# A change to a kernel

A Trainium2 kernel in Tile. Each change is traced through the code before it is run; then its result is given, and at the end why.

## The inputs

From the reference program:

~~~python
D_MODEL = 1024
BATCH = 1
SEQ = 1024
DEPTH = 1
MEM_LEN = 256
NORM_EPS = 1e-6
GDN_HEADS = 8
GDN_DK = 128
GDN_DV = 128
GDN_CONV = 4
GDN_CHUNK = 64
DIFF_HEADS = 8
DIFF_DH = 64
DIFF_Q_BLOCK = 128
MEM_HEADS = 4
MEM_DH = 256
N_BRANCH = 3
GDN_W = GDN_HEADS * GDN_DV
GDN_QKV_W = 2 * GDN_HEADS * GDN_DK + GDN_W
DIFF_W = DIFF_HEADS * 2 * DIFF_DH
MEM_W = MEM_HEADS * MEM_DH
IN_SPLITS = (GDN_QKV_W, GDN_HEADS, GDN_HEADS, GDN_W, DIFF_W, DIFF_W, DIFF_W, DIFF_W, MEM_W, MEM_W, N_BRANCH * D_MODEL)
IN_COLS = sum(IN_SPLITS)
kernel_name = "hybrid_gdn_diffattn_memxattn_gated_merge"
_drawn_inputs = setup_inputs
def setup_inputs(seed: int = 0) -> dict:
    key = jax.random.key(seed)
    ks = jax.random.split(key, 20)
    f32 = jnp.float32
    nrm = lambda k, shape, scale: jax.random.normal(k, shape, f32) * scale
    x = nrm(ks[0], (BATCH, SEQ, D_MODEL), 1.0)
    mem = nrm(ks[1], (BATCH, MEM_LEN, D_MODEL), 1.0)
    pre_norm_w = 1.0 + nrm(ks[2], (DEPTH, D_MODEL), 0.02)
    post_norm_w = 1.0 + nrm(ks[3], (DEPTH, D_MODEL), 0.02)
    w_in = nrm(ks[4], (DEPTH, D_MODEL, IN_COLS), D_MODEL ** -0.5)
    gdn_conv_w = nrm(ks[5], (DEPTH, GDN_CONV, GDN_QKV_W), GDN_CONV ** -0.5)
    gdn_a_log = jnp.log(jax.random.uniform(ks[6], (DEPTH, GDN_HEADS), f32, 1.0, 16.0))
    dt = jnp.exp(jax.random.uniform(ks[7], (DEPTH, GDN_HEADS), f32, math.log(1e-3), math.log(1e-1)))
    gdn_dt_bias = dt + jnp.log(-jnp.expm1(-dt))
    gdn_norm_w = 1.0 + nrm(ks[8], (DEPTH, GDN_DV), 0.02)
    diff_lambda = nrm(ks[9], (DEPTH, 4, DIFF_DH), 0.1)
    diff_norm_w = 1.0 + nrm(ks[10], (DEPTH, 2 * DIFF_DH), 0.02)
    mem_norm_w = 1.0 + nrm(ks[11], (DEPTH, D_MODEL), 0.02)
    w_mem_kv = nrm(ks[12], (DEPTH, D_MODEL, 2 * MEM_W), D_MODEL ** -0.5)
    w_br_gdn = nrm(ks[13], (DEPTH, GDN_W, D_MODEL), GDN_W ** -0.5)
    w_br_diff = nrm(ks[14], (DEPTH, DIFF_W, D_MODEL), DIFF_W ** -0.5)
    w_br_mem = nrm(ks[15], (DEPTH, MEM_W, D_MODEL), MEM_W ** -0.5)
    w_out = nrm(ks[16], (DEPTH, D_MODEL, D_MODEL), D_MODEL ** -0.5)
    return {"x": x, "mem": mem, "pre_norm_w": pre_norm_w, "post_norm_w": post_norm_w, "w_in": w_in, "gdn_conv_w": gdn_conv_w, "gdn_a_log": gdn_a_log, "gdn_dt_bias": gdn_dt_bias, "gdn_norm_w": gdn_norm_w, "diff_lambda": diff_lambda, "diff_norm_w": diff_norm_w, "mem_norm_w": mem_norm_w, "w_mem_kv": w_mem_kv, "w_br_gdn": w_br_gdn, "w_br_diff": w_br_diff, "w_br_mem": w_br_mem, "w_out": w_out}
def setup_inputs(seed=0):
    import zlib
    import numpy as np
    out = dict(_drawn_inputs(seed))
    spreads = {}
    factors = {'post_norm_w': 4.244,
     'gdn_norm_w': 4.863,
     'diff_lambda': 5.746,
     'diff_norm_w': 5.578,
     'mem_norm_w': 8.0}
    for name, (base, spread) in spreads.items():
        noise = np.random.default_rng([zlib.crc32(name.encode()), seed]).standard_normal(out[name].shape)
        drawn = base * np.exp(spread * noise) if base else spread * noise
        out[name] = __import__('jax').numpy.asarray(drawn.astype(out[name].dtype))
    for name, factor in factors.items():
        out[name] = (out[name] * factor).astype(out[name].dtype)
    return out
~~~

## The kernel

This version passes the check below.

~~~python
import math
from contextlib import ExitStack
import concourse.bass as bass
import concourse.tile as tile
from concourse import mybir
from concourse.masks import make_identity
from concourse._compat import with_exitstack
F32 = mybir.dt.float32
F32R = mybir.dt.float32r
AF = mybir.ActivationFunctionType
ALU = mybir.AluOpType
PSUM = bass.MemoryType.PSUM
DRAM = bass.MemoryType.DRAM
P = 128
S = 1024
D = 1024
KT = D // P
NT = S // P
H = 8
MEM = 256
EPS = 1e-6
NEG = -1.0e30
LAM_INIT = 0.8 - 0.6 * math.exp(-0.3 * 0)
C_QKV = 0
C_AB = 3072
C_Z = 3088
C_DQ = C_Z + 1024
C_DK = C_DQ + 1024
C_DV = C_DK + 1024
C_DZ = C_DV + 1024
C_MQ = C_DZ + 1024
C_MZ = C_MQ + 1024
C_G = C_MZ + 1024
def bc(ap, n):
    return ap.unsqueeze(2).to_broadcast([ap.shape[0], ap.shape[1], n])
def bm(ap, m):
    return ap.unsqueeze(1).to_broadcast([ap.shape[0], m, ap.shape[1]])
@with_exitstack
def hybrid_layer_kernel(
    ctx: ExitStack,
    tc: tile.TileContext,
    x, mem, pre_w, post_w, w_in, conv_w, a_log, dt_bias, gdn_w, lam_v, diff_w,
    mem_w, w_kv, w_bg, w_bd, w_bm, w_out, out,
):
    nc = tc.nc
    x, mem, w_in, conv_w, lam_v, w_kv, w_bg, w_bd, w_bm, w_out, out = (
        t[0] for t in (x, mem, w_in, conv_w, lam_v, w_kv, w_bg, w_bd, w_bm, w_out, out)
    )
    def pool(name, bufs=1, space=None):
        kw = {} if space is None else {"space": space}
        return tc.tile_pool(name=name, bufs=bufs, **kw)
    cp = ctx.enter_context(pool("const"))
    hp = ctx.enter_context(pool("hp"))
    yp = ctx.enter_context(pool("yp"))
    op = ctx.enter_context(pool("op"))
    wp = ctx.enter_context(pool("wp"))
    sm = ctx.enter_context(pool("sm"))
    dp = ctx.enter_context(pool("dp", space=DRAM))
    accp = ctx.enter_context(pool("accp", space=PSUM))
    sidp = ctx.enter_context(pool("sidp", space=PSUM))
    uid = [0]
    def nm(s):
        uid[0] += 1
        return f"{s}_{uid[0]}"
    def ot(shape=(P, 8, P), dt=F32):
        return op.tile(list(shape), dt, name=nm("o"), tag="o", bufs=8)
    def qt(shape=(P, S), dt=F32):
        return op.tile(list(shape), dt, name=nm("q"), tag="q", bufs=8)
    def ht():
        return hp.tile([P, D], F32R, name=nm("h"), tag="h", bufs=16)
    def yt(shape=(P, S), dt=F32):
        return yp.tile(list(shape), dt, name=nm("y"), tag="y", bufs=8)
    def acc():
        return accp.tile([P, S], F32, name=nm("acc"), tag="acc", bufs=2)
    def sd():
        return sidp.tile([P, 4, P], F32, name=nm("sd"), tag="sd", bufs=4)
    def small(shape, tag, bufs=2, dt=F32):
        return sm.tile(list(shape), dt, name=nm(tag), tag=tag, bufs=bufs)
    def cst(shape, name, dt=F32):
        return cp.tile(list(shape), dt, name=name, tag=name)
    V, A, G, T = nc.vector, nc.scalar, nc.gpsimd, nc.tensor
    ident = cst([P, P], "ident")
    make_identity(nc, ident)
    tri = cst([P, P], "tri")
    G.memset(tri, 1.0)
    G.affine_select(tri, tri, pattern=[[1, P]], compare_op=ALU.is_ge, fill=0.0, base=0, channel_multiplier=-1)
    mneg = cst([P, P], "mneg")
    G.memset(mneg, 0.0)
    G.affine_select(mneg, mneg, pattern=[[1, P]], compare_op=ALU.is_ge, fill=NEG, base=0, channel_multiplier=-1)
    ones = cst([P, P], "ones")
    G.memset(ones, 1.0)
    mhalf = cst([P, 8], "mhalf")
    G.memset(mhalf, -0.5)
    phalf = cst([P, 8], "phalf")
    G.memset(phalf, 0.5)
    NR = 96 + 8 + 8 + 1 + 1
    xts = [ot((P, D)) for _ in range(NT)]
    for t in range(3):
        nc.sync.dma_start(xts[t], x[t * P:(t + 1) * P, :])
    rows = yt([NR, P])
    nc.sync.dma_start(rows[0:96, :], conv_w.rearrange("j (t p) -> (j t) p", p=P))
    nc.sync.dma_start(rows[96:104, :], pre_w.rearrange("o (t p) -> (o t) p", p=P))
    nc.sync.dma_start(rows[104:112, :], mem_w.rearrange("o (t p) -> (o t) p", p=P))
    nc.sync.dma_start(rows[112:113, :], gdn_w)
    nc.sync.dma_start(rows[113:114, :], diff_w)
    for t in range(3, NT):
        nc.sync.dma_start(xts[t], x[t * P:(t + 1) * P, :])
    cols = cst([P, NR], "cols")
    pr = sd()
    T.transpose(pr[:, 0, :NR], rows, ident[:NR, :NR])
    V.tensor_copy(cols, pr[:, 0, :NR])
    prew = cols[:, 96:104]
    memw = cols[:, 104:112]
    gdnw = cols[:, 112:113]
    dfw = cst([P, 1], "dfw")
    V.tensor_scalar(dfw, cols[:, 113:114], 1.0 - LAM_INIT, None, op0=ALU.mult)
    def rpow(out_, in_, mul, add, half):
        t = small([P, 8], "rp", 4)
        n = in_.shape[-1]
        V.tensor_scalar(t[:, :n], in_, mul, add, op0=ALU.mult, op1=ALU.add)
        G.tensor_tensor(out_, t[:, :n], half[:, :n], op=ALU.pow)
    def wsplit(src):
        shape = list(src.shape)
        raw = wp.tile(shape, F32, name=nm("wr"), tag="wr", bufs=3)
        nc.sync.dma_start(raw, src)
        hi = wp.tile(shape, F32R, name=nm("wh"), tag="wh", bufs=2)
        A.copy(hi, raw)
        lo = wp.tile(shape, F32R, name=nm("wl"), tag="wl", bufs=2)
        V.tensor_tensor(lo, raw, hi.bitcast(F32), op=ALU.subtract)
        return hi, lo
    def wcols(w, j, col, ncol=P):
        return w[j * 512:(j + 1) * 512, col:col + ncol].rearrange("(k p) c -> p k c", p=P)
    threads = []
    def spawn(gen):
        threads.append(gen)
    def tick():
        for g in list(threads):
            if next(g, threads) is threads:
                threads.remove(g)
    def until(cond):
        while not cond():
            tick()
    def flush():
        until(lambda: not threads)
    def pause(n):
        for _ in range(n):
            yield
    def late(n, gen):
        yield from pause(n)
        yield from gen
    def gemm(w, col, hh, hl):
        ps = acc()
        for j in range(2):
            hi, lo = wsplit(wcols(w, j, col))
            for kk in range(4):
                k = 4 * j + kk
                for f in range(2):
                    sl = slice(f * 512, f * 512 + 512)
                    T.matmul(ps[:, sl], lhsT=hi[:, kk], rhs=hh[k][:, sl], start=(k == 0), stop=False)
                    T.matmul(ps[:, sl], lhsT=hi[:, kk], rhs=hl[k][:, sl], start=False, stop=False)
                for f in range(2):
                    sl = slice(f * 512, f * 512 + 512)
                    T.matmul(ps[:, sl], lhsT=lo[:, kk], rhs=hh[k][:, sl], start=False, stop=(k == 7))
                tick()
        return ps
    hh = [ht() for _ in range(KT)]
    hl = [ht() for _ in range(KT)]
    for g4 in range(2):
        xs = []
        for t4 in range(4):
            t = 4 * g4 + t4
            xt = xts[t]
            ss = small([P, 1], "ss", 4)
            A.activation(qt((P, D)), xt, AF.Square, accum_out=ss)
            rs = small([P, 1], "rs", 4)
            rpow(rs, ss, 1.0 / D, EPS, mhalf)
            V.tensor_scalar(xt, xt, rs, None, op0=ALU.mult)
            xs.append(xt)
        for k in range(KT):
            pt = sd()
            for t4 in range(4):
                T.transpose(pt[:, t4], xs[t4][:, k * P:(k + 1) * P], ident)
            sl = slice(g4 * 512, g4 * 512 + 512)
            pf = pt.rearrange("p a b -> p (a b)")
            A.activation(hh[k][:, sl], pf, AF.Copy, scale=prew[:, k:k + 1])
            V.scalar_tensor_tensor(hl[k][:, sl], pf, prew[:, k:k + 1], hh[k][:, sl].bitcast(F32),
                                   op0=ALU.mult, op1=ALU.subtract)
    os = {}
    def channels(n, o, wcol):
        res = qt()
        for b in range(2):
            pt = sd()
            for c4 in range(4):
                T.transpose(pt[:, c4], o[:, 4 * b + c4], ident)
            A.activation(res[:, b * 512:(b + 1) * 512], pt.rearrange("p a b -> p (a b)"), AF.Copy, scale=wcol)
            if b == 0:
                yield
        os[n] = res
    yscr = dp.tile([KT, P, S], F32, name="yscr")
    yh, yl = [], []
    gts = {}
    def zmul(n, zcol, tile_):
        pz = gemm(w_in, zcol + n * P, hh, hl)
        sz = tile_()
        A.activation(sz, pz, AF.Silu)
        until(lambda: n in os)
        V.tensor_tensor(os[n], os[n], sz, op=ALU.mult)
    def gate(bi, n):
        pg = gemm(w_in, C_G + bi * D + n * P, hh, hl)
        gt = xtile()
        A.activation(gt, pg, AF.Sigmoid)
        gts[n] = gt
    def branch(bi, w_b, ahead, beside=None):
        oh, ol = [], []
        for n in range(KT):
            o = os.pop(n)
            hi = yt(dt=F32R)
            A.copy(hi, o)
            lo = ot((P, S), F32R)
            V.tensor_tensor(lo, o, hi.bitcast(F32), op=ALU.subtract)
            oh.append(hi)
            ol.append(lo)
        for n in range(KT):
            if n == 4 and beside:
                spawn(beside())
            for m in range(n + ahead + 1):
                if m < KT and m >= n and m not in gts:
                    gate(bi, m)
            if bi:
                yp_ = xtile()
                nc.sync.dma_start(yp_, yscr[n])
            pb = gemm(w_b, n * P, oh, ol)
            t = gts.pop(n)
            V.tensor_tensor(t, pb, t, op=ALU.mult)
            if bi:
                G.tensor_tensor(t, t, yp_, op=ALU.add)
            if bi < 2:
                nc.sync.dma_start(yscr[n], t)
            else:
                new = (lambda: qt((P, S), F32R)) if n < 4 else ht
                hi, lo = new(), new()
                A.copy(hi, t)
                V.tensor_tensor(lo, t, hi.bitcast(F32), op=ALU.subtract)
                yh.append(hi)
                yl.append(lo)
    with ExitStack() as gx:
        gp = gx.enter_context(pool("gp"))
        def vtile(shape=(P, S), dt=F32):
            return gp.tile(list(shape), dt, name=nm("v"), tag="v", bufs=4)
        def et(shape=(P, 512), dt=F32):
            return gp.tile(list(shape), dt, name=nm("e"), tag="e", bufs=3)
        wab = et((P, KT, 2, 16), F32R)
        raw = et((P, KT, 16))
        nc.sync.dma_start(raw, w_in[:, C_AB:C_AB + 16].rearrange("(k p) c -> p k c", p=P))
        A.copy(wab[:, :, 0], raw)
        V.tensor_tensor(wab[:, :, 1], raw, wab[:, :, 0].bitcast(F32), op=ALU.subtract)
        pab = acc()
        for k in range(KT):
            for f in range(2):
                sl = slice(f * 512, f * 512 + 512)
                w2 = wab[:, k].rearrange("p a b -> p (a b)")
                T.matmul(pab[:32, sl], lhsT=w2, rhs=hh[k][:, sl], start=(k == 0), stop=False)
                T.matmul(pab[:32, sl], lhsT=w2, rhs=hl[k][:, sl], start=False, stop=(k == 7))
        ab = gp.tile([P, NT, 16], F32, name="ab")
        hdt = cst([P, 2, 8], "hdt")
        nc.sync.dma_start(hdt[:, 0], a_log.to_broadcast([P, 8]))
        nc.sync.dma_start(hdt[:, 1], dt_bias.to_broadcast([P, 8]))
        nea = cst([P, 8], "nea")
        def hc(name):
            return gp.tile([P, 8, NT], F32, name=name)
        beta, negG, negeG, eGl, eLG = (hc(n) for n in ("beta", "negG", "negeG", "eGl", "eLG"))
        gscr = dp.tile([64, P], F32, name="gscr")
        ready = set()
        def decays():
            abT = vtile((32, S))
            A.copy(abT, pab[:32])
            yield
            pt = sd()
            pv = pt.rearrange("p a b -> p (a b)")[:, :256].rearrange("p (c e) -> p c e", e=32)
            for c in range(NT):
                T.transpose(pv[:, c], abT[:, c * P:(c + 1) * P], ident[:32, :32])
            ab0 = et((P, NT, 16))
            A.copy(ab0, pv[:, :, 0:16])
            V.tensor_tensor(ab, pv[:, :, 16:32], ab0, op=ALU.add)
            A.activation(nea, hdt[:, 0], AF.Exp)
            V.tensor_scalar(nea, nea, -1.0, None, op0=ALU.mult)
            yield
            scratch = et((P, 6, 8, NT))
            gg, xa, e, s, u, acc_s = (scratch[:, n] for n in range(6))
            aT = ab[:, :, 0:8].rearrange("p c h -> p h c")
            bT = ab[:, :, 8:16].rearrange("p c h -> p h c")
            A.activation(beta, bT, AF.Exp, scale=-1.0)
            V.tensor_scalar(beta, beta, 1.0, None, op0=ALU.add)
            V.reciprocal(beta, beta)
            V.tensor_tensor(xa, aT, bc(hdt[:, 1], NT), op=ALU.add)
            V.tensor_scalar(e, xa, -1.0, None, op0=ALU.mult)
            V.tensor_tensor(e, e, xa, op=ALU.min)
            A.activation(e, e, AF.Exp)
            V.tensor_scalar(u, e, 2.0, None, op0=ALU.add)
            V.reciprocal(u, u)
            V.tensor_tensor(s, e, u, op=ALU.mult)
            V.tensor_tensor(u, s, s, op=ALU.mult)
            V.tensor_scalar(acc_s, u, 1.0 / 19, 1.0 / 17, op0=ALU.mult, op1=ALU.add)
            for n in (15, 13, 11, 9, 7, 5, 3, 1):
                V.tensor_tensor(acc_s, acc_s, u, op=ALU.mult)
                V.tensor_scalar(acc_s, acc_s, 1.0 / n, None, op0=ALU.add)
            V.tensor_tensor(acc_s, acc_s, s, op=ALU.mult)
            V.tensor_scalar(xa, xa, 0.0, None, op0=ALU.max)
            V.tensor_scalar(acc_s, acc_s, 2.0, None, op0=ALU.mult)
            V.tensor_tensor(xa, xa, acc_s, op=ALU.add)
            V.tensor_tensor(gg, xa, bc(nea, NT), op=ALU.mult)
            gflat = gg.rearrange("p h c -> p (h c)")
            yield from pause(4)
            pg = sd()
            T.matmul(pg[:, 0, :64], lhsT=tri, rhs=gflat, start=True, stop=True)
            T.matmul(pg[:, 1, :64], lhsT=ones, rhs=gflat, start=True, stop=True)
            T.matmul(pg[:64, 2, :], lhsT=gflat, rhs=tri, start=True, stop=True)
            f64 = lambda t: t.rearrange("p h c -> p (h c)")
            V.tensor_scalar(f64(negG), pg[:, 0, :64], -1.0, None, op0=ALU.mult)
            A.activation(f64(negeG), pg[:, 0, :64], AF.Exp)
            A.activation(f64(eGl), pg[:, 1, :64], AF.Exp)
            V.tensor_scalar(negeG, negeG, -1.0, None, op0=ALU.mult)
            V.tensor_tensor(f64(eLG), pg[:, 1, :64], f64(negG), op=ALU.add)
            A.activation(eLG, eLG, AF.Exp)
            gT = et((64, P))
            A.copy(gT, pg[:64, 2, :])
            nc.sync.dma_start(gscr, gT)
            ready.add("decays")
        spawn(decays())
        def conv_head(col, tile_):
            t = (col - C_QKV) // P
            ps = gemm(w_in, col, hh, hl)
            a = tile_((P, S))
            wj = lambda j: cols[:, j * 24 + t:j * 24 + t + 1]
            A.activation(a, ps, AF.Copy, scale=wj(3))
            for s_ in (1, 2, 3):
                V.scalar_tensor_tensor(a[:, s_:], ps[:, :S - s_], wj(3 - s_), a[:, s_:],
                                       op0=ALU.mult, op1=ALU.add)
            A.activation(a, a, AF.Silu)
            return a
        fj, nk = hc("fj"), hc("nk")
        lscr = [dp.tile([4, 4, 8, 32, 32], F32, name=nm("lscr")) for _ in range(2)]
        xscr = [dp.tile([2, 4, 4, 8, 32, 32], F32, name=nm("xscr")) for _ in range(2)]
        def transposed(src, b, ps):
            for c4 in range(4):
                c = 4 * b + c4
                T.transpose(ps[:, c4], src[:, c * P:(c + 1) * P], ident)
        def squares(src, ss):
            for b in range(2):
                ps = sd()
                transposed(src, b, ps)
                sq = et((P, 4, P))
                A.activation(sq, ps, AF.Square)
                V.tensor_reduce(ss[:, 4 * b:4 * b + 4], sq, axis=mybir.AxisListType.X, op=ALU.add)
                yield
        def decay(h, gm):
            nc.sync.dma_start(gm, gscr[8 * h:8 * h + 8, :].rearrange("c i -> (c i)").partition_broadcast(P))
            yield from pause(2)
            V.tensor_tensor(gm, gm, bm(mneg, 8), op=ALU.add)
            yield from pause(1)
            for c in range(8):
                A.activation(gm[:, c], gm[:, c], AF.Exp, bias=negG[:, h, c:c + 1])
        def chunk_products(b, dst, kT, rt, gm, diag=None):
            pl = sd()
            for c4 in range(4):
                cs = slice((4 * b + c4) * P, (4 * b + c4 + 1) * P)
                T.matmul(pl[:, c4], lhsT=kT[:, cs], rhs=rt[:, cs], start=True, stop=True)
            bs = slice(4 * b, 4 * b + 4)
            V.tensor_tensor(dst[:, bs], pl, gm[:, bs], op=ALU.mult)
            if diag is not None:
                tmp = et((P, 4, P))
                V.tensor_tensor(tmp, pl, bm(ident, 4), op=ALU.mult)
                V.tensor_reduce(diag[:, bs], tmp, axis=mybir.AxisListType.X, op=ALU.add)
        kT, LTs, XT, vs, qs = {}, {}, {}, {}, {}
        pre = {}
        def key(h):
            kT[h] = conv_head(C_QKV + 1024 + h * P, yt)
            spawn(key_side(h))
        def key_side(h):
            while "decays" not in ready:
                yield
            yield from pause(3)
            L = LTs[h] = ot()
            yield from decay(h, L)
            ssk = small([P, 8], "ssk")
            for b in range(2):
                chunk_products(b, L, kT[h], kT[h], L, ssk)
                yield
            V.tensor_scalar(fj[:, h], ssk, EPS, None, op0=ALU.add)
            V.reciprocal(fj[:, h], fj[:, h])
            V.tensor_tensor(fj[:, h], fj[:, h], beta[:, h], op=ALU.mult)
            G.tensor_tensor(L, L, bc(fj[:, h], P), op=ALU.mult)
            rpow(nk[:, h], ssk, 1.0, EPS, phalf)
            yield
            for b in range(4):
                sl = slice(32 * b, 32 * b + 32)
                nc.sync.dma_start(lscr[h // 4][b, h % 4].rearrange("c j i -> j c i"), L[sl, :, sl])
            ready.add(("key", h))
        def inverses(g):
            while not all(("key", 4 * g + h4) in ready for h4 in range(4)):
                yield
            nb = qt((P, 32, 32))
            xb = qt((P, 32, 32))
            yield
            nc.sync.dma_start(nb, lscr[g].rearrange("b h c j i -> (b h c) j i"))
            G.memset(xb, 0.0)
            G.memset(xb.rearrange("p i c -> p (i c)")[:, 0:1024:33], 1.0)
            tmp = yt((P, 256))
            yield from pause(2)
            for j in range(31):
                m, n = 31 - j, j + 1
                tv = tmp[:, :m * n].rearrange("p (i c) -> p i c", c=n)
                V.tensor_tensor(tv, bc(nb[:, j, j + 1:32], n), bm(xb[:, j, 0:n], m), op=ALU.mult)
                V.tensor_tensor(xb[:, j + 1:32, 0:n], xb[:, j + 1:32, 0:n], tv, op=ALU.subtract)
                if 5 < j < 26 or j % 2:
                    yield
            V.tensor_copy(nb.rearrange("p c i -> p i c"), xb)
            yield
            nc.sync.dma_start(xscr[g][0].rearrange("b h c j i -> (b h c) j i"), nb)
            nc.sync.dma_start(xscr[g][1].rearrange("b h c j i -> (b h c) j i"), xb)
            yield
            for h4 in (0, 2):
                yield from combine(g, h4)
        def combine(g, h4):
            hs = (4 * g + h4, 4 * g + h4 + 1)
            Xd = yt((P, 2, 8, 64))
            G.memset(Xd, 0.0)
            for n, h in enumerate(hs):
                XT[h] = qt((P, 8, P))
                G.memset(XT[h], 0.0)
            yield
            for n, h in enumerate(hs):
                for b in range(4):
                    sl = slice(32 * b, 32 * b + 32)
                    nc.sync.dma_start(XT[h][sl, :, sl], xscr[g][0, b, h4 + n].rearrange("c j i -> j c i"))
                    if b < 3:
                        cs = slice(32 * (b % 2), 32 * (b % 2) + 32)
                        nc.sync.dma_start(Xd[sl, n, :, cs], xscr[g][1, b, h4 + n].rearrange("c i j -> i c j"))
            yield from pause(3)
            full = lambda p_: p_.rearrange("p a b -> p (a b)")
            pair = lambda p_: full(p_).rearrange("p (n c i) -> p n c i", n=2, c=8)
            both = [(n, c, LTs[hs[n]], XT[hs[n]]) for n in range(2) for c in range(8)]
            W = et((P, 2, 8, 32))
            w0, w1 = pair(sd()), pair(sd())
            for n, c, L, X in both:
                T.matmul(w0[32:64, n, c], lhsT=L[0:32, c, 32:64], rhs=Xd[0:32, n, c, 0:32], start=True, stop=True)
                T.matmul(w1[96:128, n, c], lhsT=L[64:96, c, 96:128], rhs=Xd[64:96, n, c, 0:32], start=True, stop=True)
            V.tensor_copy(W[32:64], w0[32:64])
            A.copy(W[96:128], w1[96:128])
            yield
            x0, x1 = pair(sd()), pair(sd())
            for n, c, L, X in both:
                T.matmul(x0[0:32, n, c], lhsT=W[32:64, n, c], rhs=X[32:64, c, 32:64], start=True, stop=True)
                T.matmul(x0[32:64, n, c], lhsT=X[32:64, c, 32:64], rhs=W[32:64, n, c], start=True, stop=True)
                T.matmul(x1[64:96, n, c], lhsT=W[96:128, n, c], rhs=X[96:128, c, 96:128], start=True, stop=True)
            V.tensor_scalar(Xd[32:64, :, :, 0:32], x0[32:64], -1.0, None, op0=ALU.mult)
            for n, h in enumerate(hs):
                V.tensor_scalar(XT[h][0:32, :, 32:64], x0[0:32, n], -1.0, None, op0=ALU.mult)
                A.activation(XT[h][64:96, :, 96:128], x1[64:96, n], AF.Copy, scale=-1.0)
            yield
            W2 = yt((P, 2, 8, 64))
            half = lambda p_: full(p_).rearrange("p (c i) -> p c i", c=8)
            for n, h in enumerate(hs):
                p2 = half(sd())
                for c in range(8):
                    T.matmul(p2[64:128, c], lhsT=LTs[h][0:64, c, 64:128], rhs=Xd[0:64, n, c], start=True, stop=True)
                A.copy(W2[64:128, n], p2[64:128])
            yield
            for n, h in enumerate(hs):
                p3 = half(sd())
                for c in range(8):
                    T.matmul(p3[0:64, c], lhsT=W2[64:128, n, c], rhs=XT[h][64:128, c, 64:128], start=True, stop=True)
                V.tensor_scalar(XT[h][0:64, :, 64:128], p3[0:64], -1.0, None, op0=ALU.mult)
            yield
            ready.update(("inv", h) for h in hs)
        def val(h):
            vs[h] = conv_head(C_QKV + 2048 + h * P, vtile)
            spawn(val_side(h))
        def val_side(h):
            yield from pause(5)
            v3 = vs[h].rearrange("p (c d) -> p c d", d=P)
            for b in range(2):
                pv_ = sd()
                transposed(vs[h], b, pv_)
                bs = slice(4 * b, 4 * b + 4)
                V.tensor_tensor(v3[:, bs], pv_, bc(nk[:, h, bs], P), op=ALU.mult)
                yield
            vs[h] = v3
            ready.add(("val", h))
        def qry(h):
            qs[h] = conv_head(C_QKV + h * P, ot)
            spawn(qry_side(h))
        def qry_side(h):
            AT = ot()
            yield from decay(h, AT)
            ssq = small([P, 8], "ssq", 4)
            yield from squares(qs[h], ssq)
            eg = [et() for _ in range(2)]
            for f in range(2):
                nc.sync.dma_start(eg[f], gscr[8 * h + 4 * f:8 * h + 4 * f + 4, :].rearrange("c i -> (c i)").partition_broadcast(P))
            yield from pause(2)
            for b in range(2):
                chunk_products(b, AT, kT[h], qs[h], AT)
                A.activation(eg[b], eg[b], AF.Exp)
                yield
            for f in range(2):
                sl = slice(f * 512, f * 512 + 512)
                G.tensor_tensor(qs[h][:, sl], qs[h][:, sl], eg[f], op=ALU.mult)
            pre[h] = (AT, ssq)
            yield
            ready.add(("qry", h))
        def scan(h0):
            hs = (h0, h0 + 1)
            while not all((w, h) in ready for w in ("val", "qry", "inv") for h in hs):
                yield
            sso = {h: small([P, 8], "sso", 4) for h in hs}
            St = {}
            for c in range(8):
                cs = slice(c * P, (c + 1) * P)
                kd, So = {}, dict(St)
                pa = sd()
                for n, h in enumerate(hs):
                    if c:
                        T.matmul(pa[:, n], lhsT=kT[h][:, cs], rhs=So[h], start=True, stop=True)
                for n, h in enumerate(hs):
                    if c < 7:
                        T.transpose(pa[:, 2 + n], kT[h][:, cs], ident)
                for n, h in enumerate(hs):
                    if c:
                        V.scalar_tensor_tensor(vs[h][:, c], pa[:, n], negeG[:, h, c:c + 1], vs[h][:, c],
                                               op0=ALU.mult, op1=ALU.add)
                    if c < 7:
                        kd[h] = small([P, P], "kd", 2)
                        A.activation(kd[h], pa[:, 2 + n], AF.Copy, scale=eLG[:, h, c:c + 1])
                yield
                py = sd()
                for n, h in enumerate(hs):
                    T.matmul(py[:, n], lhsT=XT[h][:, c], rhs=vs[h][:, c], start=True, stop=True)
                yv = small([P, 2, P], "yv", 2)
                for n, h in enumerate(hs):
                    V.tensor_scalar(yv[:, n], py[:, n], fj[:, h, c:c + 1], None, op0=ALU.mult)
                yield
                if c < 7:
                    for n, h in enumerate(hs):
                        T.matmul(py[:, 2 + n], lhsT=kd[h], rhs=yv[:, n], start=True, stop=True)
                po = sd()
                for n, h in enumerate(hs):
                    if c:
                        T.matmul(po[:, n], lhsT=qs[h][:, cs], rhs=So[h], start=True, stop=False)
                    T.matmul(po[:, n], lhsT=pre[h][0][:, c], rhs=yv[:, n], start=(c == 0), stop=True)
                for n, h in enumerate(hs):
                    if c < 7:
                        St[h] = small([P, P], f"St{n}", 2)
                        if c:
                            V.scalar_tensor_tensor(St[h], So[h], eGl[:, h, c:c + 1], py[:, 2 + n],
                                                   op0=ALU.mult, op1=ALU.add)
                        else:
                            V.tensor_copy(St[h], py[:, 2 + n])
                for n, h in enumerate(hs):
                    A.copy(vs[h][:, c], po[:, n])
                    A.activation(po[:, n], po[:, n], AF.Square, accum_out=sso[h][:, c:c + 1])
                yield
            for h in hs:
                ssq = pre[h][1]
                V.tensor_scalar(ssq, ssq, P * EPS, P * EPS * EPS, op0=ALU.mult, op1=ALU.add)
                V.scalar_tensor_tensor(sso[h], sso[h], 1.0 / P, ssq, op0=ALU.mult, op1=ALU.add)
                G.tensor_tensor(sso[h], sso[h], mhalf, op=ALU.pow)
                G.tensor_tensor(vs[h], vs[h], bc(sso[h], P), op=ALU.mult)
                spawn(late(4, channels(h, vs[h], gdnw)))
        def scans():
            for h0 in range(0, H, 2):
                yield from scan(h0)
        def blocks():
            for g in range(2):
                yield from inverses(g)
        spawn(blocks())
        spawn(scans())
        for h in range(4):
            key(h)
        for h0 in (0, 2):
            for step in (val, qry):
                step(h0)
                step(h0 + 1)
        for h in range(4, 8):
            key(h)
        for h0 in (4, 6):
            for step in (val, qry):
                step(h0)
                step(h0 + 1)
        for n in range(6):
            zmul(n, C_Z, yt)
        flush()
    xp = ctx.enter_context(pool("xp"))
    def xtile():
        return xp.tile([P, S], F32, name=nm("x"), tag="x", bufs=6)
    for n in range(6, KT):
        zmul(n, C_Z, xtile)
    gate(0, 0)
    branch(0, w_bg, 1)
    base = xtile()
    ii = xp.tile([P, S], mybir.dt.int32, name="ii", tag="x", bufs=6)
    G.iota(ii, pattern=[[1, S]], base=-896, channel_multiplier=-1)
    G.tensor_copy(base, ii)
    G.tensor_scalar(base, base, 8.0, None, op0=ALU.mult)
    G.affine_select(base, base, pattern=[[-1, S]], compare_op=ALU.is_ge, fill=NEG, base=896, channel_multiplier=1)
    lv = xp.tile([P, 4, 64], F32, name="lv", tag="x", bufs=6)
    nc.sync.dma_start(lv, lam_v.rearrange("a b -> (a b)").partition_broadcast(P))
    pr2 = xp.tile([P, 2, 64], F32, name="pr2", tag="x", bufs=6)
    V.tensor_tensor(pr2[:, 0], lv[:, 0], lv[:, 1], op=ALU.mult)
    V.tensor_tensor(pr2[:, 1], lv[:, 2], lv[:, 3], op=ALU.mult)
    l2 = small([P, 2], "l2", 1)
    V.tensor_reduce(l2, pr2, axis=mybir.AxisListType.X, op=ALU.add)
    A.activation(l2, l2, AF.Exp)
    nlam = cst([P, 1], "nlam")
    V.tensor_tensor(nlam, l2[:, 1:2], l2[:, 0:1], op=ALU.subtract)
    V.tensor_scalar(nlam, nlam, LAM_INIT, None, op0=ALU.subtract)
    def copy_head(col):
        ps = gemm(w_in, col, hh, hl)
        a = xtile()
        A.copy(a, ps)
        return a
    LO, HI = slice(0, 64), slice(64, 128)
    def split_k(col):
        ps = gemm(w_in, col, hh, hl)
        res = []
        for a, b in ((LO, HI), (HI, LO)):
            t = yt(dt=F32R)
            A.copy(t[a], ps[a])
            V.tensor_tensor(t[b], ps[a], t[a].bitcast(F32), op=ALU.subtract)
            res.append(t)
        return res
    def split_q(col, h):
        ps = gemm(w_in, col, hh, hl)
        f = 2.0 ** (h + 1)
        res = []
        ql = xp.tile([P, S], F32R, name=nm("ql"), tag="x", bufs=6)
        for a, b in ((LO, HI), (HI, LO)):
            t = yt(dt=F32R)
            A.activation(t[a], ps[a], AF.Copy, scale=f)
            A.activation(t[b], ps[a], AF.Copy, scale=f)
            V.scalar_tensor_tensor(ql[a], ps[a], f, t[a].bitcast(F32), op0=ALU.mult, op1=ALU.subtract)
            res.append(t)
        return res, ql
    def diff_side(h, q2, ql, k2, vT):
        l0 = small([P, 8], "l0")
        sso = small([P, 8], "dso")
        scl = 0.125 * 2.0 ** -(h + 1)
        s, mxs = {}, {}
        def scores(i, m):
            w = (i + 1) * P
            off = 896 - i * P
            if m == 0:
                mxs[i] = small([P, 2, 2], "mx", 4)
                if w <= 512:
                    both = ot((P, 2, 512))
                    s[i] = [both[:, 0], both[:, 1]]
                else:
                    s[i] = [ot((P, S)), ot((P, S))]
            st, mx = s[i][m], mxs[i]
            r = (LO, HI)[m]
            cuts = (0, 384, w) if w == 640 else (0, w) if w <= 512 else (0, 512, w)
            for j, (u, e) in enumerate(zip(cuts, cuts[1:])):
                ps = sd().rearrange("p a b -> p (a b)")
                T.matmul(ps[:, :e - u], lhsT=q2[m][:, i * P:(i + 1) * P], rhs=k2[m][:, u:e],
                         start=True, stop=False)
                T.matmul(ps[:, :e - u], lhsT=ql[r, i * P:(i + 1) * P], rhs=k2[m][r, u:e],
                         start=False, stop=True)
                V.tensor_tensor_reduce(st[:, u:e], ps[:, :e - u], base[:, off + u:off + e], 1.0,
                                       NEG if u == 0 else mx[:, 0, m:m + 1], op0=ALU.add, op1=ALU.max,
                                       accum_out=mx[:, j, m:m + 1])
            return w > 512
        def weights(i):
            w = (i + 1) * P
            s0, s1 = s[i]
            ng = small([P, 2], "ng", 4)
            V.tensor_scalar(ng, mxs[i][:, (w - 1) // 512], -scl, None, op0=ALU.mult)
            l1 = small([P, 1], "l1", 4)
            A.activation(s0[:, :w], s0[:, :w], AF.Exp, bias=ng[:, 0:1], scale=scl, accum_out=l0[:, i:i + 1])
            A.activation(s1[:, :w], s1[:, :w], AF.Exp, bias=ng[:, 1:2], scale=scl, accum_out=l1)
            c1 = small([P, 1], "c1", 4)
            V.reciprocal(c1, l1)
            V.scalar_tensor_tensor(c1, c1, l0[:, i:i + 1], nlam, op0=ALU.mult, op1=ALU.mult)
            V.scalar_tensor_tensor(s0[:, :w], s1[:, :w], c1, s0[:, :w], op0=ALU.mult, op1=ALU.add)
        def tokens(vt, b):
            pvv = sd()
            for c4 in range(4):
                c = 4 * b + c4
                T.transpose(pvv[:, c4], vT[:, c * P:(c + 1) * P], ident)
            A.copy(vt[:, 4 * b:4 * b + 4], pvv)
        def turn(i, b):
            pT = s[i][1].rearrange("p (a b) -> p a b", b=P)
            n = min(4, i + 1 - b)
            pp = sd()
            for c4 in range(n):
                T.transpose(pp[:, c4], s[i][0][:, (b + c4) * P:(b + c4 + 1) * P], ident)
            if b == 0:
                A.copy(pT[:, b:b + n], pp[:, :n])
            else:
                V.tensor_copy(pT[:, b:b + n], pp[:, :n])
        def values(i):
            pT = s[i][1].rearrange("p (a b) -> p a b", b=P)
            po = sd()
            for c in range(i + 1):
                T.matmul(po[:, 0], lhsT=pT[:, c], rhs=vt[:, c], start=(c == 0), stop=(c == i))
            A.copy(o[:, i], po[:, 0])
            A.activation(po[:, 0], po[:, 0], AF.Square, accum_out=sso[:, i:i + 1])
        while h and ("diff", h - 1) not in ready:
            yield
        for i in range(NT + 2):
            if i < NT:
                if scores(i, 0):
                    yield
                scores(i, 1)
                weights(i)
                if i:
                    yield
            if i == 1:
                vt = ot()
                tokens(vt, 0)
                tokens(vt, 1)
                o = ot()
            if 1 <= i <= NT:
                turn(i - 1, 0)
                yield
                if i > 4:
                    turn(i - 1, 4)
                    yield
            if i >= 2:
                values(i - 2)
                if i < NT + 1:
                    yield
        V.tensor_tensor(l0, l0, l0, op=ALU.mult)
        V.tensor_scalar(l0, l0, EPS, None, op0=ALU.mult)
        V.scalar_tensor_tensor(sso, sso, 1.0 / P, l0, op0=ALU.mult, op1=ALU.add)
        G.tensor_tensor(sso, sso, mhalf, op=ALU.pow)
        G.tensor_tensor(o, o, bc(sso, P), op=ALU.mult)
        ready.add(("diff", h))
        yield from pause(5)
        yield from channels(h, o, dfw)
    mh, ml = [], []
    def mem_norm():
        mts = []
        for t in range(2):
            mt = qt((P, D))
            nc.sync.dma_start(mt, mem[t * P:(t + 1) * P, :])
            mts.append(mt)
        for _ in range(2):
            mh.append(qt((P, 4, MEM), F32R))
            ml.append(qt((P, 4, MEM), F32R))
        yield from pause(4)
        sq = qt((P, D))
        for mt in mts:
            ss = small([P, 1], "ss", 4)
            A.activation(sq, mt, AF.Square, accum_out=ss)
            rs = small([P, 1], "rs", 4)
            rpow(rs, ss, 1.0 / D, EPS, mhalf)
            yield
            V.tensor_scalar(mt, mt, rs, None, op0=ALU.mult)
            yield
        for k2 in range(4):
            pt = sd()
            for kk in range(2):
                for t in range(2):
                    T.transpose(pt[:, 2 * kk + t], mts[t][:, (2 * k2 + kk) * P:(2 * k2 + kk + 1) * P], ident)
            for kk in range(2):
                k = 2 * k2 + kk
                src = pt[:, 2 * kk:2 * kk + 2].rearrange("p a b -> p (a b)")
                A.activation(mh[k // 4][:, k % 4], src, AF.Copy, scale=memw[:, k:k + 1])
                V.scalar_tensor_tensor(ml[k // 4][:, k % 4], src, memw[:, k:k + 1],
                                       mh[k // 4][:, k % 4].bitcast(F32), op0=ALU.mult, op1=ALU.subtract)
            yield
    for h in range(H):
        k2 = split_k(C_DK + h * P)
        q2, ql = split_q(C_DQ + h * P, h)
        if h >= 2:
            zmul(h - 2, C_DZ, xtile)
        vT = copy_head(C_DV + h * P)
        spawn(diff_side(h, q2, ql, k2, vT))
    zmul(H - 2, C_DZ, xtile)
    for n in range(3):
        gate(1, n)
    zmul(H - 1, C_DZ, xtile)
    branch(1, w_bd, 1, mem_norm)
    mk = [[ot((P, 4, MEM), F32R) for _ in range(2)] for _ in range(2)]
    flush()
    for n in range(KT):
        pm = acc()
        for j in range(2):
            hi, lo = wsplit(wcols(w_kv, j, n * P))
            for kk in range(4):
                T.matmul(pm[:, :MEM], lhsT=hi[:, kk], rhs=mh[j][:, kk], start=(j + kk == 0), stop=False)
                T.matmul(pm[:, :MEM], lhsT=hi[:, kk], rhs=ml[j][:, kk], start=False, stop=False)
                T.matmul(pm[:, :MEM], lhsT=lo[:, kk], rhs=mh[j][:, kk], start=False, stop=(j == 1 and kk == 3))
        hi, lo = (t[:, n % 4] for t in mk[n // 4])
        A.copy(hi, pm[:, :MEM])
        V.tensor_tensor(lo, pm[:, :MEM], hi.bitcast(F32), op=ALU.subtract)
    mv = [[ot((P, D), F32R) for _ in range(2)] for _ in range(2)]
    for f in range(2):
        pm = acc()
        for k in range(KT):
            hi, lo = wsplit(w_kv[k * P:(k + 1) * P, D + f * 512:D + (f + 1) * 512])
            for t in range(2):
                ts_ = slice(t * P, (t + 1) * P)
                T.matmul(pm[:, t * 512:(t + 1) * 512], lhsT=mh[k // 4][:, k % 4, ts_], rhs=hi, start=(k == 0), stop=False)
                T.matmul(pm[:, t * 512:(t + 1) * 512], lhsT=mh[k // 4][:, k % 4, ts_], rhs=lo, start=False, stop=False)
                T.matmul(pm[:, t * 512:(t + 1) * 512], lhsT=ml[k // 4][:, k % 4, ts_], rhs=hi, start=False, stop=(k == 7))
        for t in range(2):
            hi, lo = (m[:, f * 512:(f + 1) * 512] for m in mv[t])
            A.copy(hi, pm[:, t * 512:(t + 1) * 512])
            V.tensor_tensor(lo, pm[:, t * 512:(t + 1) * 512], hi.bitcast(F32), op=ALU.subtract)
    def split_head(col):
        ps = gemm(w_in, col, hh, hl)
        hi, lo = yt(dt=F32R), yt(dt=F32R)
        A.copy(hi, ps)
        V.tensor_tensor(lo, ps, hi.bitcast(F32), op=ALU.subtract)
        return hi, lo
    PASSES = ((0, 0), (0, 1), (1, 0))
    def mem_side(h, q2):
        while h and ("mem", h - 1) not in ready:
            yield
        pT = [[yt(dt=F32R) for _ in range(2)] for _ in range(2)]
        pms = {}
        def scores(i2):
            ps = sd().rearrange("p (a b) c -> p a (b c)", a=2)
            for a in range(2):
                i = 2 * i2 + a
                for d in range(2):
                    n = 2 * h + d
                    for u, v in PASSES:
                        T.matmul(ps[:, a], lhsT=q2[d][u][:, i * P:(i + 1) * P], rhs=mk[n // 4][v][:, n % 4],
                                 start=(d + u + v == 0), stop=(d + u == 2))
            mx = small([P, 2], "mmx", 4)
            V.tensor_reduce(mx, ps, axis=mybir.AxisListType.X, op=ALU.max)
            V.tensor_scalar(mx, mx, -1.0 / 16, None, op0=ALU.mult)
            pm = pms[i2] = xp.tile([P, 2, MEM], F32, name=nm("pm"), tag="x", bufs=6)
            lm = small([P, 2], "lm", 4)
            for a in range(2):
                A.activation(pm[:, a], ps[:, a], AF.Exp, bias=mx[:, a:a + 1], scale=1.0 / 16,
                             accum_out=lm[:, a:a + 1])
            V.reciprocal(lm, lm)
            G.tensor_tensor(pm, pm, bc(lm, MEM), op=ALU.mult)
        def turn(i2):
            pp = sd()
            for mt in range(2):
                for a in range(2):
                    T.transpose(pp[:, 2 * mt + a], pms[i2][:, a, mt * P:(mt + 1) * P], ident)
            for mt in range(2):
                src = pp[:, 2 * mt:2 * mt + 2].rearrange("p a b -> p (a b)")
                hi, lo = (t[:, i2 * 256:(i2 + 1) * 256] for t in pT[mt])
                A.copy(hi, src)
                V.tensor_tensor(lo, src, hi.bitcast(F32), op=ALU.subtract)
        yield from pause(2)
        for i2 in range(6):
            if i2 < 4:
                scores(i2)
                yield
            if i2 >= 2:
                turn(i2 - 2)
                yield
        for d in range(2):
            r = qt()
            cs = slice(h * 256 + d * P, h * 256 + (d + 1) * P)
            for f in range(2):
                sl = slice(f * 512, f * 512 + 512)
                po = sd().rearrange("p a b -> p (a b)")
                for mt in range(2):
                    for u, v in PASSES:
                        T.matmul(po, lhsT=mv[mt][u][:, cs], rhs=pT[mt][v][:, sl],
                                 start=(mt + u + v == 0), stop=(mt + u == 2))
                A.copy(r[:, sl], po)
                yield
            os[2 * h + d] = r
        ready.add(("mem", h))
    wh, wl = [], []
    def out_half(k, f):
        sl = slice(f * 512, f * 512 + 512)
        raw = wp.tile([P, 512], F32, name=nm("wr"), tag="wr", bufs=3)
        nc.sync.dma_start(raw, w_out[k * P:(k + 1) * P, sl])
        A.copy(wh[k][:, sl], raw)
        V.tensor_tensor(wl[k][:, sl], raw, wh[k][:, sl].bitcast(F32), op=ALU.subtract)
    def out_weights():
        for k in range(4):
            wh.append(ht())
            wl.append(ht())
            for f in range(2):
                out_half(k, f)
                yield from pause(2)
    for h in range(4):
        spawn(mem_side(h, [split_head(C_MQ + h * 256 + d * P) for d in range(2)]))
        if h:
            for n in (2 * h - 2, 2 * h - 1):
                zmul(n, C_MZ, xtile)
    for n in range(2):
        gate(2, n)
    for n in (6, 7):
        zmul(n, C_MZ, xtile)
    branch(2, w_bm, 3, out_weights)
    flush()
    for k in range(4, KT):
        wh.append(yt(dt=F32R))
        wl.append(ot((P, D), F32R))
        for f in range(2):
            out_half(k, f)
    pw = xtile()
    nc.sync.dma_start(pw, post_w.to_broadcast([P, D]))
    def finish(t, po):
        ts_ = slice(t * P, (t + 1) * P)
        xr = xtile()
        nc.sync.dma_start(xr, x[ts_, :])
        res = xtile()
        rs = small([P, 1], "frs", 2)
        A.activation(res, po, AF.Square, accum_out=rs)
        rpow(rs, rs, 1.0 / D, EPS, mhalf)
        V.scalar_tensor_tensor(res, po, rs, pw, op0=ALU.mult, op1=ALU.mult)
        G.tensor_tensor(res, res, xr, op=ALU.add)
        nc.sync.dma_start(out[ts_, :], res)
    def products(po, t, ks):
        ts_ = slice(t * P, (t + 1) * P)
        for k in ks:
            for lt, rt in ((yh, wh), (yh, wl), (yl, wh)):
                for f in range(2):
                    T.matmul(po[:, f * 512:(f + 1) * 512], lhsT=lt[k][:, ts_], rhs=rt[k][:, f * 512:(f + 1) * 512],
                             start=(k == 0 and lt is yh and rt is wh), stop=(k == 7 and lt is yl))
    pos = [acc(), acc()]
    for t in range(2):
        products(pos[t], t, range(4))
    for t in range(2):
        products(pos[t], t, range(4, KT))
        finish(t, pos[t])
    for t in range(2, NT):
        po = acc()
        products(po, t, range(KT))
        finish(t, po)
_INS = ["x", "mem", "pre_norm_w", "post_norm_w", "w_in", "gdn_conv_w", "gdn_a_log", "gdn_dt_bias", "gdn_norm_w",
        "diff_lambda", "diff_norm_w", "mem_norm_w", "w_mem_kv", "w_br_gdn", "w_br_diff", "w_br_mem", "w_out"]
_OUT = (1, 1024, 1024)
def kernel(**inputs):
    import numpy as _np
    import concourse.bacc as _bacc
    from concourse.bass_utils import run_bass_kernel_spmd as _run
    nc = _bacc.Bacc("TRN2", target_bir_lowering=False, num_devices=1)
    arrays, args = {}, []
    for name in _INS:
        a = _np.ascontiguousarray(inputs[name])
        arrays[f"in_{name}_dram"] = a
        args.append(nc.dram_tensor(f"in_{name}_dram", a.shape, mybir.dt.from_np(a.dtype), kind="ExternalInput").ap())
    args.append(nc.dram_tensor("out_0_dram", _OUT, F32, kind="ExternalOutput").ap())
    with tile.TileContext(nc) as tc:
        hybrid_layer_kernel(tc, *args)
    r = _run(nc, [arrays], core_ids=[0])
    return r.results[0]["out_0_dram"]
~~~

## The check

Each version is built for the chip and then run in the instruction-level simulator with its race detector on. The run must end, and the outputs must be finite and agree with the reference within bounds. A version can fail by a data race, a semaphore race, a deadlock, NaN or inf, wrong values, a read of memory that it has not written, or a refusal by the build. The simulator fills memory that was never written with NaN and refuses most reads of bytes that still belong to an earlier tile. Tile gives a tile its slot at its first write; tiles of one tag take their slots in the order in which the code first writes them, while other ready work may be reordered; a deadlock over slots is found when the kernel is built.

## Change 1, to the kernel above

~~~diff
--- before.py
+++ after.py
@@ -271,6 +271,7 @@
         beta, negG, negeG, eGl, eLG = (hc(n) for n in ("beta", "negG", "negeG", "eGl", "eLG"))
         gscr = dp.tile([64, P], F32, name="gscr")
         ready = set()
+        blk = tri.rearrange("p (a i) -> p a i", a=4)
         def decays():
             abT = vtile((32, S))
             A.copy(abT, pab[:32])
@@ -325,6 +326,11 @@
             gT = et((64, P))
             A.copy(gT, pg[:64, 2, :])
             nc.sync.dma_start(gscr, gT)
+            G.memset(tri, 1.0)
+            G.affine_select(blk, blk, pattern=[[-32, 4], [0, 32]], compare_op=ALU.is_ge, fill=0.0, base=0,
+                            channel_multiplier=1)
+            G.affine_select(blk, blk, pattern=[[32, 4], [0, 32]], compare_op=ALU.is_ge, fill=0.0, base=31,
+                            channel_multiplier=-1)
             ready.add("decays")
         spawn(decays())
         def conv_head(col, tile_):
@@ -368,9 +374,10 @@
             bs = slice(4 * b, 4 * b + 4)
             V.tensor_tensor(dst[:, bs], pl, gm[:, bs], op=ALU.mult)
             if diag is not None:
-                tmp = et((P, 4, P))
-                V.tensor_tensor(tmp, pl, bm(ident, 4), op=ALU.mult)
-                V.tensor_reduce(diag[:, bs], tmp, axis=mybir.AxisListType.X, op=ALU.add)
+                for c4 in range(4):
+                    c = 4 * b + c4
+                    V.tensor_tensor_reduce(pl[:, c4], pl[:, c4], ident, 1.0, 0.0, op0=ALU.mult, op1=ALU.add,
+                                           accum_out=diag[:, c:c + 1])
         kT, LTs, XT, vs, qs = {}, {}, {}, {}, {}
         pre = {}
         def key(h):
@@ -436,29 +443,52 @@
                     if b < 3:
                         cs = slice(32 * (b % 2), 32 * (b % 2) + 32)
                         nc.sync.dma_start(Xd[sl, n, :, cs], xscr[g][1, b, h4 + n].rearrange("c i j -> i c j"))
+            WX = et((P, 2, 2, 4, 32))
+            Wd, Xs = WX[:, 0], WX[:, 1]
+            for n in range(2):
+                for p_ in range(2):
+                    nc.sync.dma_start(Xs[:, n, 2 * p_:2 * p_ + 2],
+                                      xscr[g][0, 2 * p_ + 1, h4 + n].rearrange("(q a) j i -> (a j) q i", a=4))
+            XB = yt((P, 8, 4, 32))
+            Lo = XB.rearrange("p g a i -> p (g a i)")[:, :512].rearrange("p (n c i) -> p n c i", n=2, c=8)
+            for n, h in enumerate(hs):
+                for p_ in range(2):
+                    ks = slice(64 * p_, 64 * p_ + 32)
+                    nc.sync.dma_start(Lo[ks, n], LTs[h][ks, :, 64 * p_ + 32:64 * p_ + 64])
             yield from pause(3)
             full = lambda p_: p_.rearrange("p a b -> p (a b)")
-            pair = lambda p_: full(p_).rearrange("p (n c i) -> p n c i", n=2, c=8)
-            both = [(n, c, LTs[hs[n]], XT[hs[n]]) for n in range(2) for c in range(8)]
-            W = et((P, 2, 8, 32))
-            w0, w1 = pair(sd()), pair(sd())
-            for n, c, L, X in both:
-                T.matmul(w0[32:64, n, c], lhsT=L[0:32, c, 32:64], rhs=Xd[0:32, n, c, 0:32], start=True, stop=True)
-                T.matmul(w1[96:128, n, c], lhsT=L[64:96, c, 96:128], rhs=Xd[64:96, n, c, 0:32], start=True, stop=True)
-            V.tensor_copy(W[32:64], w0[32:64])
-            A.copy(W[96:128], w1[96:128])
-            yield
-            x0, x1 = pair(sd()), pair(sd())
-            for n, c, L, X in both:
-                T.matmul(x0[0:32, n, c], lhsT=W[32:64, n, c], rhs=X[32:64, c, 32:64], start=True, stop=True)
-                T.matmul(x0[32:64, n, c], lhsT=X[32:64, c, 32:64], rhs=W[32:64, n, c], start=True, stop=True)
-                T.matmul(x1[64:96, n, c], lhsT=W[96:128, n, c], rhs=X[96:128, c, 96:128], start=True, stop=True)
+            Wb = et((P, 2, 2, P))
+            pq = [(p_, q) for p_ in range(2) for q in range(2)]
+            ws = [full(sd()).rearrange("p (n q i) -> p n q i", n=2, q=2) for _ in range(2)]
+            for n in range(2):
+                for q in range(2):
+                    for p_, w in enumerate(ws):
+                        ks, c4 = slice(64 * p_, 64 * p_ + 32), slice(4 * q, 4 * q + 4)
+                        T.matmul(w[:, n, q], lhsT=Lo[ks, n, c4].rearrange("p c i -> p (c i)"), rhs=Xd[ks, n, c4, 0:32],
+                                 start=True, stop=True)
+            V.tensor_tensor(Wb.rearrange("p n q i -> p (n q) i"), ws[0].rearrange("p n q i -> p (n q) i"), bm(tri, 4),
+                            op=ALU.mult)
+            for p_, w in enumerate(ws):
+                for a in range(4):
+                    sl = slice(32 * a, 32 * a + 32)
+                    A.copy(Wd[sl, :, 2 * p_:2 * p_ + 2], w[sl, :, :, sl])
+            yield
+            V.tensor_tensor(XB, Xs.rearrange("p n g i -> p (n g) i").unsqueeze(2).to_broadcast([P, 8, 4, 32]),
+                            bm(tri, 8).rearrange("p m (a i) -> p m a i", a=4), op=ALU.mult)
+            x0 = full(sd()).rearrange("p (n c i) -> p n c i", n=2, c=8)
+            for n in range(2):
+                for p_, q in pq:
+                    c4, m = slice(4 * q, 4 * q + 4), 2 * p_ + q
+                    if p_ == 0:
+                        T.matmul(x0[32:64, n, c4], lhsT=Xs[:, n, m], rhs=Wb[:, n, q], start=True, stop=True)
+                    T.matmul(x0[64 * p_:64 * p_ + 32, n, c4], lhsT=Wd[:, n, m],
+                             rhs=XB[:, 4 * n + m].rearrange("p a i -> p (a i)"), start=True, stop=True)
             V.tensor_scalar(Xd[32:64, :, :, 0:32], x0[32:64], -1.0, None, op0=ALU.mult)
             for n, h in enumerate(hs):
                 V.tensor_scalar(XT[h][0:32, :, 32:64], x0[0:32, n], -1.0, None, op0=ALU.mult)
-                A.activation(XT[h][64:96, :, 96:128], x1[64:96, n], AF.Copy, scale=-1.0)
-            yield
-            W2 = yt((P, 2, 8, 64))
+                A.activation(XT[h][64:96, :, 96:128], x0[64:96, n], AF.Copy, scale=-1.0)
+            yield
+            W2 = XB.rearrange("p g a i -> p (g a i)").rearrange("p (n c i) -> p n c i", n=2, c=8)
             half = lambda p_: full(p_).rearrange("p (c i) -> p c i", c=8)
             for n, h in enumerate(hs):
                 p2 = half(sd())
~~~

### Trace

1. The hunks in order.
- `blk`: a [P,4,32] view of `tri`.
- `decays`: `tri` is rewritten on GpSimd (memset, two `affine_select`) before `ready.add("decays")`.
- `chunk_products`: the "e" tile `tmp` goes; four `tensor_tensor_reduce` write `pl[:, c4]` in place in PSUM and accumulate into `diag[:, c]`.
- `combine`: new `WX` and `Wb` (tag "e", 3 slots), `XB` (tag "y", 8 slots) with views `Lo` and `W2`, new DMAs into `Xs` and `Lo`, batched matmuls into `ws[0]`, `ws[1]`, `x0` (tag "sd", 4 slots).

2. The mask. The first select computes p − 32a ≥ 0, the second 31 + 32a − p ≥ 0. For p=0, a=0: 0 and 31, kept. For p=40, a=1: 8 and 23, kept; a=0: 31−40 < 0, zeroed. For p=127, a=3: 31 and 0, kept. So `tri` becomes block-diagonal ones. The old triangular readers, `lhsT=tri` and `rhs=tri`, come earlier in `decays`, and the memset is a tracked write-after-read on the same tile. No later code wants the triangular form; `decay` uses `mneg`. `combine` follows `inverses`, which needs ("key", h), which needs "decays", so the mask is traced before its reads.

3. The diagonal. `V.tensor_tensor(dst[:, bs], pl, gm[:, bs], ...)` reads `pl` before the in-place write, on the same tile. Only `pl` is a PSUM tensor input; `ident` is SBUF, and the write is fp32. The initial value 0.0 plus sum over i of pl[p,i]·ident[p,i] gives pl[p,p]. Trips b=0,1 cover c=0..7 of `ssk`. Every matmul into a later "sd" tile starts its group with `start=True`, so the vector write leaves no trace there.

4. Layouts. `L[j,c,i]` has key j on partitions. `xb` holds X[i,col], `nb` its transpose. `xscr[g][0]` holds X^T blocks, `xscr[g][1]` X blocks. `Xs[(a j), n, 2p_+q, i]` comes from block b = 2p_+1, chunk 4q+a: X_b^T[j,i]. The merge `(a j)` has strides 1024 and 32 with j of size 32, so it is one step of 32 elements. The last dim is 128 contiguous bytes. p_=0,1 fills m=0..3, so all of `Xs` is written.

5. `Lo[ks, n]` takes `LTs[h][ks, :, 64p_+32:64p_+64]` on partitions 0:32 and 64:96. The matmul reads only those partitions. `Lo[ks, n, c4]` is 128 contiguous elements, M=128, K=32; `Xd[ks, n, c4, 0:32]` is N=128 with the same start partition. `Xd[64:96, n, :, 0:32]` is written by trip b=2 (`cs` 0:32). The output w[(a,i),(a',k)] on a=a' equals the old W for chunk 4q+a.

6. Do row tiles collide in a bank? The Trainium skill, PSUM — Partial Sum Buffer, states that different row tiles may not write one bank at once. Rows 0:32 go to `ws[0]`, rows 64:96 to `ws[1]`, two live tiles and so two banks. Each matmul overwrites its own 128 columns: (n,q) = (0,0) at 0:128, (1,1) at 384:512. A later `start=True` clears bits, not data, and nothing accumulates. The vector and scalar reads of `ws[0]` share a bank, and Tile serializes two engines within one tensor.

7. `Wb = ws[0] * bm(tri, 4)` is block-diagonal W for pair 0, all finite. `A.copy(Wd[sl, :, 2p_:2p_+2], w[sl, :, :, sl])` runs for a=0..3, p_=0,1 and fills all of `Wd`, with equal partitions on both sides.

8. `XB` overwrites `Lo`. The write comes after the matmuls that read `Lo` on the same tile, so Tile orders it; all 128×1024 elements are written. Its inputs have three free dims, both start at partition 0. XB[(a,j), 4n+m, a', i] = X_b^T[j,i] when a=a'.
- First product, p_=0, m=q: out[i,(a',k)] = sum over j of X1^T[j,i]·W[j,k] = X1·W for chunk 4q+a', the old `x0[32:64]`.
- Second product: out[k,(a',i)] = sum over j of W[j,k]·X_b^T[j,i], the old `x0[0:32]` for p_=0 and old `x1[64:96]` for p_=1.
All use K=128, one row tile, with column tiles at 0, 32, 64 in separate quadrants. The readers touch partitions 0:96, every (n,c) written.

9. `W2` is a view of `XB` as [n,8,64] = 1024 elements. `A.copy(W2[64:128, n], ...)` follows the x0 matmuls on the same tile, and `p3` reads exactly those partitions.

10. Tag "y" slots. Could `Xd` and `XB` starve? `XB` is now first written at the start of `combine`. At g=0 the live tiles are `kT[0..3]`, `Xd`, `XB`, plus any of `kT[4..7]` already written. `kT[0]` is freed only by `scan(0)`, which needs combine(0,0), and `kT[2]` needs combine(0,2). The trace order decides this, so the ticks are counted at 8 per gemm.
- `decays`: yields at ticks 1, 2, pause 3–6, ready at 7.
- `key_side(3)` is spawned after tick 32: pause 33–35, decay 36–38, products 39, 40, then 41, ready at 42.
- `blocks` precedes it in the list and sees it at 43: yield 43, pause 44–45. The j loop yields for 6..25 (20) plus 1, 3, 5, 27, 29 (5), ticks 46–70; then 71, 72.
- combine(0,0): yields 73, 74–76, 77, 78, 79, 80; combine(0,2) runs 81–88.
- `key(4)` spans ticks 97–104, so `kT[4]` is written after both, and at most 6 "y" tiles are live.

11. g=1. `key(7)` ends at 128, ready 138, seen 139; combine(1,0) starts at 169, combine(1,2) at 177. `scan(0)` starts at 81 (qry(1) finished earlier) and ends near 105. qry(3) is spawned after 96 and ready near 107, so `scan(2)` ends near 132. `kT[0..3]` are thus released in trace order before 169. Live: `kT[4..7]`, `tmp` finished, `Xd`, `XB`. The `zmul` "y" tiles begin after 192. The yield count of `combine` is unchanged, so later timing holds.

12. Tag "e", 3 slots. `WX` is now held from the tick after the first yield (74) through the x0 matmuls (78); `Wb` from 77 to 78. In `qry_side`, `eg[0]`, `eg[1]` are held about five ticks, and `sq` briefly. The qry gemms end at 56, 64, 88, 96.
- qry(1): decay 65–67, squares 68–69, eg 70, freed at 74 by the GpSimd multiply. At 74 `blocks` runs first: `WX` with two eg makes 3, which fits.
- combine(0,2): `WX` 82–86; qry(2) starts at 89. No overlap.
- g=1: qry gemms end at 152, 160, 184, 192. qry(5): eg 166–170, `WX` written 170, again 3. combine(1,2): `WX` 178–182; qry(6) starts at 185.
- `Wb` at 77, 85, 173, 181 meets only `WX`.
At 74 and 170 any "e" tile earlier than the two eg has all readers traced earlier and independent of `WX`. Sizes stay within the slots: `WX` and `Wb` 2 KiB, `XB` 4 KiB. PSUM use drops from four "sd" tiles to three.

13. Weighing. The algebra matches the removed code and every new read has a prior write. The tightest place is tag "e" at ticks 74 and 170, closed by three live tiles against `bufs=3`. The riskiest access is the `XB` write over `Lo`, closed by `Lo` being a view of the same tile, read by earlier matmuls. A builder refusal of the strided moving operand or the in-place reduce remains possible but is not shown by the lines. The forecast is a pass.

Verdict before the run: it passes the check (chance of passing: 77 in 100).

### Result

The version passed the check.

## Why change 1 passed

A near version failed with a data race:

~~~text
PsumBankConflict: PSUM bank conflict (core 0): PE WRITE(sd_220_1485) and the earlier PE WRITE(sd_220_1485) both use PSUM bank 7, partitions 0-31, and nothing orders them: the earlier instruction is PE instruction #687 and engine PE is only synchronized with PE instructions through #668. PSUM collision: two Tensor Engine matmuls from different row tiles (stationary operands at SBUF partitions 0 and 64, tiling mode 32x128) write the same PSUM bank quadrant (partitions 0-127 and 0-127) without ordering. The PE array runs different row tiles of one tiling mode concurrently; on trn2 this is NRT error 1004 (PSUM_COLLISION) at 4 or more fp32 columns per matmul and silently wrong sums at 1-2 columns [cut]
~~~

From that version to this one:

~~~diff
--- before.py
+++ after.py
@@ -460,15 +460,18 @@
             Wb = et((P, 2, 2, P))
             pq = [(p_, q) for p_ in range(2) for q in range(2)]
-            for n, h in enumerate(hs):
-                w = sd()
-                for p_, q in pq:
-                    ks, c4 = slice(64 * p_, 64 * p_ + 32), slice(4 * q, 4 * q + 4)
-                    T.matmul(w[:, 2 * p_ + q], lhsT=Lo[ks, n, c4].rearrange("p c i -> p (c i)"), rhs=Xd[ks, n, c4, 0:32],
-                             start=True, stop=True)
-                V.tensor_tensor(Wb[:, n], w[:, 0:2], bm(tri, 2), op=ALU.mult)
+            ws = [full(sd()).rearrange("p (n q i) -> p n q i", n=2, q=2) for _ in range(2)]
+            for n in range(2):
+                for q in range(2):
+                    for p_, w in enumerate(ws):
+                        ks, c4 = slice(64 * p_, 64 * p_ + 32), slice(4 * q, 4 * q + 4)
+                        T.matmul(w[:, n, q], lhsT=Lo[ks, n, c4].rearrange("p c i -> p (c i)"), rhs=Xd[ks, n, c4, 0:32],
+                                 start=True, stop=True)
+            V.tensor_tensor(Wb.rearrange("p n q i -> p (n q) i"), ws[0].rearrange("p n q i -> p (n q) i"), bm(tri, 4),
+                            op=ALU.mult)
+            for p_, w in enumerate(ws):
                 for a in range(4):
                     sl = slice(32 * a, 32 * a + 32)
-                    A.copy(Wd[sl, n], w[sl, :, sl])
-                yield
+                    A.copy(Wd[sl, :, 2 * p_:2 * p_ + 2], w[sl, :, :, sl])
+            yield
             V.tensor_tensor(XB, Xs.rearrange("p n g i -> p (n g) i").unsqueeze(2).to_broadcast([P, 8, 4, 32]),
                             bm(tri, 8).rearrange("p m (a i) -> p m a i", a=4), op=ALU.mult)
~~~

The change batches the first merge product into K=32 matmuls with `ks = slice(64 * p_, 64 * p_ + 32)`. The operands `Lo[ks, n, c4]` therefore start at SBUF partition 0 or 64, which are two row tiles, and both now write all 128 output partitions. The deciding rule is in the message, and the Trainium skill, PSUM — Partial Sum Buffer, states it too: different row tiles may not write one bank and quadrant at once, and software must keep them apart.

The near version had one `w = sd()` per head and wrote `w[:, 2 * p_ + q]` for both values of `p_`. Both row tiles landed in one 2 KiB tile, matching the message: `sd_220_1485` twice, bank 7, stationary operands at partitions 0 and 64. Disjoint columns do not help, and 128 columns per matmul exceeds the 4 at which the message gives error 1004.

This version allocates `ws = [... for _ in range(2)]` and picks the tile with `for p_, w in enumerate(ws)`, so each bank receives one row tile. The original kernel had the same guard in `w0, w1 = pair(sd()), pair(sd())`. The `x0` matmuls share a bank, but their stationary operands span all 128 partitions, so no second row tile exists. A chip run of this version: not run.

The trace in hindsight. Step 6 decided it: rows 0:32 go to `ws[0]` and rows 64:96 to `ws[1]`, two banks, the very place where the near version failed. Step 13 ranked the `XB` write over `Lo` as the riskiest access, below which this bank split should not have stood. Step 12 says "PSUM use drops from four "sd" tiles to three": that counts only the two rewritten stages; with the two `p2` and two `p3` tiles, `combine` goes from eight to seven. The result settles step 13's open doubts: the builder accepted the strided `Xd[ks, n, c4, 0:32]` operand and the in-place `tensor_tensor_reduce`, and the "e" and "y" slots gave no deadlock.

To carry over. When small-K matmuls are batched or regrouped so that their operands start at different SBUF partitions (here 0 and 64), list for each PSUM tile the start partitions of the matmuls that write it. Two row tiles of one tiling mode writing the same quadrants need separate PSUM banks or an ordering between them, even on disjoint columns.
